# A change to a kernel

A Trainium2 kernel in raw Bass for eight cores. Each change is traced through the code before it is run; then its result is given, and at the end why.

## The inputs

From the reference program:

~~~python
D_MODEL = 1024
BATCH = 32
SEQ = 2048
DEPTH = 1
HEAD_DIM = 64
N_HEADS = D_MODEL // HEAD_DIM
N_HEADS_NA = N_HEADS // 2
N_HEADS_DIL = N_HEADS - N_HEADS_NA
GRID_W = 64
NA_ROWS_MAX = 8
NA_COLS = 16
DIL_PAIRS = ((128, 1), (512, 4), (2048, 16))
ROPE_THETA = 10000.0
N_GROUPS = 4
EXPERTS_PER_GROUP = 8
N_EXPERTS = N_GROUPS * EXPERTS_PER_GROUP
TOP_K_IN_GROUP = 2
D_EXPERT = 512
PLE_DIM = 256
EPS = 1e-6
NEG = -1e30
kernel_name = "hybrid_na_dilated_hiermoe_encoder"
def setup_inputs(seed: int = 0) -> dict:
    key = jax.random.key(seed)
    ks = jax.random.split(key, 23)
    f32 = jnp.float32
    D = D_MODEL
    na_w = N_HEADS_NA * HEAD_DIM
    dil_w = N_HEADS_DIL * HEAD_DIM
    def nrm(k, shape, sc):
        return sc * jax.random.normal(k, shape, f32)
    def gain(k, shape):
        return 1.0 + 0.05 * jax.random.normal(k, shape, f32)
    return {
        "x": nrm(ks[0], (BATCH, SEQ, D), 1.0),
        "p": nrm(ks[1], (DEPTH, BATCH, SEQ, PLE_DIM), 1.0),
        "g_attn": gain(ks[2], (DEPTH, D)),
        "w_qkv": nrm(ks[3], (DEPTH, D, 3 * D), D ** -0.5),
        "q_norm_na": gain(ks[4], (DEPTH, HEAD_DIM)),
        "k_norm_na": gain(ks[5], (DEPTH, HEAD_DIM)),
        "rpb_na": nrm(ks[6], (DEPTH, N_HEADS_NA, 2 * NA_ROWS_MAX - 1, 2 * NA_COLS - 1), 0.5),
        "q_norm_dil": gain(ks[7], (DEPTH, HEAD_DIM)),
        "k_norm_dil": gain(ks[8], (DEPTH, HEAD_DIM)),
        "g_out_na": gain(ks[9], (DEPTH, na_w)),
        "g_out_dil": gain(ks[10], (DEPTH, dil_w)),
        "w_o": nrm(ks[11], (DEPTH, D, D), D ** -0.5),
        "g_ffn": gain(ks[12], (DEPTH, D)),
        "w_router_group": nrm(ks[13], (DEPTH, D, N_GROUPS), D ** -0.5),
        "b_router_group": nrm(ks[14], (DEPTH, N_GROUPS), 0.01),
        "w_router_expert": nrm(ks[15], (DEPTH, N_GROUPS, D, EXPERTS_PER_GROUP), D ** -0.5),
        "b_router_expert": nrm(ks[16], (DEPTH, N_GROUPS, EXPERTS_PER_GROUP), 0.01),
        "w_exp_gate": nrm(ks[17], (DEPTH, N_EXPERTS, D, D_EXPERT), D ** -0.5),
        "w_exp_up": nrm(ks[18], (DEPTH, N_EXPERTS, D, D_EXPERT), D ** -0.5),
        "w_exp_down": nrm(ks[19], (DEPTH, N_EXPERTS, D_EXPERT, D), D_EXPERT ** -0.5),
        "g_ple": gain(ks[20], (DEPTH, D)),
        "w_ple_gate": nrm(ks[21], (DEPTH, D, D), D ** -0.5),
        "w_ple_proj": nrm(ks[22], (DEPTH, PLE_DIM, D), PLE_DIM ** -0.5),
    }
~~~

## The kernel

This version passes the check below. Parts that the changes do not touch are left out, as marked.

~~~python
import contextlib
import heapq
import numpy as np
import concourse.bass as bass
import concourse.mybir as mybir
from concourse.bass_utils import run_bass_kernel_spmd
F32 = mybir.dt.float32
BF16 = mybir.dt.bfloat16
U8 = mybir.dt.uint8
U32 = mybir.dt.uint32
ALU = mybir.AluOpType
AF = mybir.ActivationFunctionType
AX = mybir.AxisListType
S = 2048
D = 1024
NCORES = 8
EPS = 1e-6
NE = 32
MR = 576
MT = 5
NA_ = 7
NV = NE * NA_
SEM_EPOCH = 12000
BIG = 1e30
NEGB = -30000.0
class Alloc:
    def __init__(self, name, lo, hi):
        self.name = name
        self.lo = lo
        self.hi = hi
        self.over = []
        self.bufs = []
        self.uses = 0
        self.seen = {}
        self.written = -1
class Buf:
    def __init__(self, name="", alloc=None, excl=False):
        self.name = name
        self.alloc = alloc
        self.last_w = None
        self.pw = []
        self.readers = []
        self.excl = excl
# ... lines 44 to 48 left out
        if alloc is not None:
            alloc.bufs.append(self)
    def users(self):
        u = list(self.readers) + list(self.pw)
        if self.last_w is not None:
# ... lines 54 to 58 left out
        self.count = 0
        self.handle = None
class Tile:
    def __init__(self, pool, name):
        self.pool = pool
        self.buf = Buf(name, excl=True)
        self.buf.tile = self
# ... lines 66 to 69 left out
    def ap(self):
        b0 = self.pool.slots[self.slot]
        return self.pool.psall[:, 512 * b0:512 * (b0 + self.pool.width)]
class Pool:
    def __init__(self, psall, slots, width):
        self.psall = psall
# ... lines 76 to 80 left out
    def head(self):
        while self.next < len(self.order) and self.order[self.next].slot is not None:
# ... lines 83 to 86 left out
class Op:
    __slots__ = ("alts", "deps", "is_dma", "dsem", "nbytes", "prio", "idx", "eng", "fns", "start", "fin", "need_inc",
                 "sem", "val", "succ", "nd", "ts", "te", "first_of", "last_of", "ready", "know", "grp")
# ... lines 90 to 106 left out
class Prog:
    ENGS = ("pe", "act", "dve", "pool", "sp")
    def __init__(self, nc):
        self.nc = nc
        self.E = {"pe": nc.tensor, "act": nc.scalar, "dve": nc.vector, "pool": nc.gpsimd, "sp": nc.sync}
# ... lines 112 to 127 left out
    def op(self, alts, reads=(), writes=(), pwrites=(), dma=None, nbytes=0, prio=None, after=()):
        o = Op(alts, self.prio if prio is None else prio, len(self.ops))
        deps = o.deps
        reads = list(reads)
        writes = list(writes)
        for b in reads:
            if b.alloc is not None:
                assert b.written >= 0, f"{b.name} read before it is written"
                for ov in b.alloc.over:
                    assert ov.written < b.written, f"{b.name} read after {ov.name} was written over it"
# ... lines 138 to 195 left out
    def schedule(self, rate=285e3, lat=1.9):
# ... lines 197 to 219 left out
        left = len(ops)
# ... lines 221 to 233 left out
        while left:
# ... lines 235 to 274 left out
            for a in o.alts:
                ready[a[0]].remove(o)
                if a[0] == e:
                    al = a
# ... lines 279 to 305 left out
    def emit(self, stack, final):
# ... lines 307 to 329 left out
        for e in self.ENGS:
            for k in range(ep[e] + 1):
                handles[(e, k)] = stack.enter_context(nc.semaphore(f"s_{e}_{k}"))
        for s in self.dsems:
            if s.count:
                s.handle = stack.enter_context(nc.semaphore(f"d_{s.name}"))
# ... lines 336 to 368 left out
        for s in final:
            if s.count:
                self.E["sp"].wait_ge(s.handle, s.count)
        self.nwait = nwait
class Arena:
# ... lines 374 to 376 left out
        self.P = P
        self.top = 0
        self.peak = 0
    def alloc(self, shape, dtype, name="", bufs=1):
        isz = 2 if dtype == BF16 else 4
        n = int(np.prod(shape))
        size = (n * isz + 31) // 32 * 32
        off = self.top
        self.top += size
        self.peak = max(self.peak, self.top)
        assert self.top <= self.n, f"SBUF arena overflow at {name}: {self.top} > {self.n}"
        ap = self.t[:, off:off + n * isz].bitcast(dtype)
        if len(shape) == 2:
            ap = ap.rearrange("p (a b) -> p a b", a=shape[0])
        elif len(shape) == 3:
            ap = ap.rearrange("p (a b c) -> p a b c", a=shape[0], b=shape[1])
        al = self.P.alloc_reg(name, off, off + size)
        if bufs == 1:
            return ap, Buf(name, al)
        return ap, [Buf(f"{name}{i}", al) for i in range(bufs)]
# ... lines 397 to 430 left out
def _na_bias(rpb):
# ... lines 432 to 436 left out
    for R in range(4):
        kind = _na_kind(R)
        for blks, n, ms in _na_groups(R):
            vals = np.empty((8, 128, n), np.float32)
            for (I, J, r0, nr, c0, nc_, off) in blks:
# ... lines 442 to 446 left out
                ci = np.clip(kc - c + 15, 0, 30)
# ... lines 448 to 499 left out
def _rope_tables():
    half = 32
    inv = np.float32(10000.0) ** (-(np.arange(half, dtype=np.float32) / np.float32(half)))
    ang = np.arange(S, dtype=np.float32)[:, None] * inv[None, :].astype(np.float32)
# ... lines 504 to 507 left out
def _ck_layout():
    o = 0
    for n, w in (("ident", 128), ("wr", 288), ("brow", 36), ("gA", 8), ("gO", 8), ("gP", 8), ("gF", 8), ("m01", 1),
                 ("m2", 1), ("mneg", 1), ("pcol", 1), ("mhalf", 1), ("desc4", 4), ("desc32", 32), ("iota", NV), ("iotab", 128)):
# ... lines 512 to 515 left out
_CT = {"G4": (0, 512), "sel": (512, 64), "perm": (576, 128), "tri": (704, 128)}
_CT_N = 832
def _const_tables(inp):
# ... lines 519 to 525 left out
    wcat = np.concatenate([f("w_router_group")[0]] + [f("w_router_expert")[0][g] for g in range(4)], axis=1)
# ... lines 527 to 536 left out
    put("pcol", p[:, None])
    put("mhalf", -0.5)
    put("desc4", 4 - np.arange(4)[None, :])
    put("desc32", 32 - np.arange(32)[None, :])
    put("iota", np.arange(NV)[None, :])
    put("iotab", np.arange(128)[None, :])
    ct = np.zeros((128, _CT_N), np.float32)
    for gi, (qn, kn) in enumerate((("q_norm_na", "k_norm_na"), ("q_norm_dil", "k_norm_dil"))):
        for t, n in enumerate((qn, kn)):
            g = f(n).reshape(64)
            for h in range(2):
                for st in range(3):
                    rows = p[row == 4 * st + 2 * t + h]
                    c0 = (2 * gi + t) * 128 + 64 * h
                    ct[rows[:, None], c0 + np.arange(64)[None, :]] = g[None, :]
    for t in range(2):
        for h in range(2):
            for st in range(3):
                ct[64 * h:64 * h + 64, 512 + 32 * t + 4 * st + 2 * t + h] = 1.0
# ... lines 556 to 562 left out
def build_program(nseq=4, NT=7):
    nc = bass.Bass("TRN2", target_bir_lowering=False)
    def din(name, shape):
        return nc.dram_tensor(name, list(shape), F32, kind="ExternalInput").ap()
    def dscr(name, shape, dt):
        return nc.dram_tensor(name, list(shape), dt).ap()
    NCK = 16 * nseq
    NTOK = S * nseq
    x = din("x", [nseq, S, D])
    pin = din("p", [nseq, S, 256])
    w_qkv = din("w_qkv", [D, 3 * D])
    w_o = din("w_o", [D, D])
    w_eg = din("w_eg", [NE, D, 512])
    w_eu = din("w_eu", [NE, D, 512])
    w_ed = din("w_ed", [NE, 512, D])
    w_pg = din("w_pg", [D, D])
    w_pp = din("w_pp", [256, D])
    g_ffn = din("g_ffn", [1, D])
# ... lines 581 to 584 left out
    c_cos = din("c_cos", [128, S])
    c_sin = din("c_sin", [128, S])
    out = nc.dram_tensor("out", [nseq, S, D], F32, kind="ExternalOutput").ap()
    wqk_d = dscr("wqk_d", [8, 128, 2048], BF16)
    wv_d = dscr("wv_d", [128, 8, D], BF16)
    wo_d = dscr("wo_d", [128, 8, D], BF16)
    wpg_d = dscr("wpg_d", [128, 8, D], BF16)
    eb_d = dscr("eb_d", [4, 128, _NA_TOT], BF16)
    vna_d = [dscr(f"vna_d{i}", [S, 768], BF16) for i in range(2)]
    vdl_d = [dscr(f"vdl_d{i}", [4, S, 192], BF16) for i in range(2)]
    x1_d = dscr("x1_d", [NTOK, D], F32)
    h2_d = dscr("h2_d", [NTOK, D], BF16)
    NYR = NE * MR + NT * 128
    tab_d = dscr("tab_d", [128 * NV, 1], U32)
    y_d = dscr("y_d", [NYR, D], F32)
    wx_d = [dscr(f"wx_d{i}", [NE * 128, 4096], BF16) for i in range(3)]
    P = Prog(nc)
    P.tiles = []
    stack = contextlib.ExitStack()
# ... lines 604 to 609 stand in the diff
    def ptile(pool, name=""):
        t = pool.tile(name)
        P.tiles.append(t)
        return t
    DP = "dve"
    FS, FO = 70.0, 0.0
    def d_act(n, small=0.15):
        return small + 0.00084 * n
    def d_dve(n, slow=False):
        return 0.14 + (0.00107 if slow else 0.00055) * n
    def d_pool(n):
        return 0.12 + 0.0021 * n
    def pe(fns, dur, r, w, prio=None):
        return P.op([("pe", dur, fns)], r, w, prio=prio)
    def V(tile, lo=0, hi=None, pat=None, bf=False, rows=None, **kw):
        def f():
            a = tile.ap()
            if bf:
                a = a.bitcast(BF16)
            a = a[:, lo:hi] if rows is None else a[rows, lo:hi]
            return a.rearrange(pat, **kw) if pat else a
        return f
    def trs(t, src, n, idn, bf):
        def one(k):
            o = V(t, k * 128, (k + 1) * 128, bf=bf)
            return lambda e: e.transpose(o(), src(k), idn)
        return [one(k) for k in range(n)]
    def mm(o, l, rh, st, sp):
        return lambda e: e.matmul(o() if callable(o) else o, lhsT=l, rhs=rh, start=st, stop=sp, skip_group_check=True)
    def act(o, i, func, r, w, n, prio=None, **kw):
        return P.op([("act", d_act(n), [lambda e: e.activation(out=R_(o), in_=R_(i), func=func, **kw)])], r, w,
# ... lines 641 to 643 left out
    def tt(o, a, b, opx, r, w, n, slow=True, eng="dve", prio=None):
        f = [lambda e: e.tensor_tensor(out=R_(o), in0=R_(a), in1=R_(b), op=opx)]
        alts = []
        if "dve" in eng:
            alts.append(("dve", d_dve(n, slow), f))
        if "pool" in eng:
            alts.append(("pool", d_pool(n), f))
        return P.op(alts, r, w, prio=prio)
    def square(o, a, r, w, n):
        return P.op([("dve", d_dve(n), [lambda e: e.tensor_tensor(out=o, in0=a, in1=a, op=ALU.mult)]),
                     ("act", d_act(n), [lambda e: e.activation(out=o, in_=a, func=AF.Square)])], r, w)
    def ts(o, a, s1, s2, op0, op1, r, w, n, slow=True, eng="dve", prio=None):
        if s2 is None:
            f = [lambda e: e.tensor_scalar(out=R_(o), in0=R_(a), scalar1=s1, scalar2=None, op0=op0)]
        else:
            f = [lambda e: e.tensor_scalar(out=R_(o), in0=R_(a), scalar1=s1, scalar2=s2, op0=op0, op1=op1)]
        alts = []
        if "dve" in eng:
            alts.append(("dve", d_dve(n, slow), f))
        if "pool" in eng:
            alts.append(("pool", 0.12 + 0.001 * n, f))
        return P.op(alts, r, w, prio=prio)
    def stt(o, a, sc, b, op0, op1, r, w, n, prio=None):
        return P.op([("dve", 0.14 + 0.00118 * n, [lambda e: e.scalar_tensor_tensor(
            out=R_(o), in0=R_(a), scalar=sc, in1=R_(b), op0=op0, op1=op1)])], r, w, prio=prio)
    def cp(o, i, r, w, n, eng="act dve", slow=True, prio=None):
        alts = []
        if "dve" in eng:
            alts.append(("dve", d_dve(n, slow), [lambda e: e.tensor_copy(out=R_(o), in_=R_(i))]))
        if "act" in eng:
            alts.append(("act", d_act(n), [lambda e: e.copy(out=R_(o), in_=R_(i))]))
        if "pool" in eng:
            alts.append(("pool", 0.12 + 0.001 * n, [lambda e: e.tensor_copy(out=R_(o), in_=R_(i))]))
        return P.op(alts, r, w, prio=prio)
    def red(o, i, opx, r, w, n, prio=None):
        return P.op([("dve", d_dve(n, True), [lambda e: e.tensor_reduce(out=R_(o), in_=R_(i), axis=AX.X, op=opx)])],
                    r, w, prio=prio)
    def recip(o, i, r, w, n, prio=None):
        return P.op([("dve", 0.07 + 0.0066 * n, [lambda e: e.reciprocal(out=R_(o), in_=R_(i))])], r, w, prio=prio)
    def gsem(b):
        if b.gsem is None:
            b.gsem = P.sem("g_" + b.name)
        return b.gsem
    def load(o, i, r, w, nbytes, eng="sp", prio=None, after=(), pw=()):
        b = (list(w) + list(pw))[0]
        if eng == "pool":
            lsem = gsem(b)
        else:
            if b.lsem is None:
                b.lsem = P.sem("l_" + b.name)
            lsem = b.lsem
        return P.op([(eng, 0.07 if eng == "sp" else 0.95, [lambda e: e.dma_start(out=o, in_=i)])], r, w, pw,
                    dma=lsem, nbytes=nbytes, prio=prio, after=after)
    def store(o, i, src, pw, nbytes, eng="sp", prio=None):
        if src.ssem is None:
            src.ssem = P.sem("s_" + src.name)
        return P.op([(eng, 0.07, [lambda e: e.dma_start(out=o, in_=i)])], [src], [], pw, dma=src.ssem, nbytes=nbytes,
                    prio=prio)
    def gather(o, src, ix, r, w, nbytes, prio=None):
        return P.op([("pool", 1.25, [lambda e: e.indirect_dma_start(
            out=o, out_offset=None, in_=src, in_offset=bass.IndirectOffsetOnAxis(ap=ix, axis=0))])], r, w,
            dma=gsem(w[0]), nbytes=nbytes, prio=prio)
    ck, bCK = ar.alloc([_CK_N], F32, "ck")
    def C(n):
        o, w = _CK[n]
        return ck[:, o:o + w]
    ident_f = C("ident")
    Wr = C("wr").rearrange("p (k j) -> p k j", j=36)
    ident_b, bIb = ar.alloc([128], BF16, "identb")
    perm_b, bPerm = ar.alloc([128], BF16, "permb")
    tri_b, bTri = ar.alloc([128], BF16, "trib")
    ones_b, bOnes = ar.alloc([128], BF16, "onesb")
    sel_b, bSel = ar.alloc([64], BF16, "selb")
# ... lines 717 to 724 stand in the diff
    Tix, bTix = ar.alloc([NV], U32, "tix")
    Ttl, bTtl = ar.alloc([NT], U32, "ttl")
    Wia, bWia = ar.alloc([NT], U32, "wia")
    six = [ar.alloc([NCK], U32, f"six{k}") for k in range(2)]
    rs_t = [[ar.alloc([16], F32, f"rs{i}_{j}") for j in range(2)] for i in range(2)]
    sm, bSm = ar.alloc([64], F32, "sm", bufs=16)
    persist = ar.top
    dW = {n: Buf(n) for n in [f"wqk{i}" for i in range(8)] + ["wv", "wo", "wpg", "h2d", "yd", "tab"]}
    for i in range(3):
        dW[f"wx{i}"] = Buf(f"wx{i}")
    bEBd = [Buf(f"ebd{i}") for i in range(4)]
    bX1d = [Buf(f"x1d{i}") for i in range(NCK)]
    xT, bXT = ar.alloc([8, S], BF16, "xT", bufs=16)
    oT_lo = ar.top
    oT = ar.t[:, oT_lo:oT_lo + 8 * S * 2].bitcast(BF16).rearrange("p (a b) -> p a b", a=8)
    bOT = []
    for i in range(8):
        bOT += ar.alloc([S], BF16, f"oT{i}", bufs=4)[1]
    csT, bCS = ar.alloc([2, S], BF16, "cs", bufs=2)
    mk, bMk = ar.alloc([_MK_TOT], BF16, "mask")
    wo_lo = ar.top
    EBk = [ar.alloc([2, _NA_LEN[k]], BF16, f"eb{k}") for k in range(3)]
    abr = ar.ring(2, [2, 512], BF16, "ab")
    assert ar.top <= wo_lo + 16384
    ar.top = wo_lo
    Wo = ar.t[:, wo_lo:wo_lo + 16384].bitcast(BF16).rearrange("p (a b) -> p a b", a=8)
    bWo = [ar.alloc([4, D], BF16, f"Wo{i}")[1] for i in range(2)]
    base_T = ar.top
# ... lines 753 to 755 left out
    QK[2] = ar.alloc([2, S], BF16, "QK2", bufs=8)
    lnr = ar.ring(1, [512], F32, "lnr")
    hir = ar.ring(1, [512], BF16, "hi")
    in_hi = ar.top
    QK[0] = ar.alloc([2, S], BF16, "QK0", bufs=8)
    QK[1] = ar.alloc([2, S], BF16, "QK1", bufs=8)
# ... lines 762 to 767 left out
    def vslot(i):
        v_lo = ar.top
# ... lines 770 to 774 left out
        ar.top = v_lo
        v1 = ar.alloc([16, 192], BF16, f"v1_{i}")
        v2 = ar.alloc([16, 192], BF16, f"v2_{i}")
        v3 = ar.alloc([16, 192], BF16, f"v3_{i}")
        Vreg[i] = (vn, vm, v1, v2, v3)
# ... lines 780 to 783 left out
    sqo = [ar.alloc([S], BF16, "sqo", bufs=4)]
    T_hi = ar.top
    ar.top = base_T
    xs = ar.ring(3, [D], F32, "xs")
    xb = ar.ring(2, [D], BF16, "xb")
    Wvn, bWvn = ar.alloc([8, 512], BF16, "wvn")
    vst = ar.ring(2, [4, 192], BF16, "vsn")
    assert ar.top <= in_hi, (ar.top, in_hi)
    ar.top = vlo[1]
    xr = ar.ring(4, [D], F32, "xr")
    x1T = ar.ring(2, [8, 128], F32, "x1T")
    h2 = ar.ring(2, [D], BF16, "h2")
    CUT = 10
    Lg, bL = ar.alloc([16, 36], F32, "Lg", bufs=2)
    assert ar.top <= T_hi, (ar.top, T_hi)
    ar.top = oT_lo + 4 * 4096
    def route_set(n):
        return dict(rsm=ar.alloc([24, n], F32, "rsm", bufs=24), Mb=ar.alloc([32 * n], BF16, "Mb"),
                    rt=ar.ring(5, [n, 32], F32, "rt"), t4=ar.alloc([n, 4], F32, "t4"),
                    tku=ar.alloc([n], U32, "tku"), ixs=[ar.alloc([n], U32, f"ixs{k}_{n}") for k in range(2)])
    RS = [route_set(16)]
    Lr, bLr = ar.alloc([16, 36], F32, "Lr")
    assert ar.top <= oT_lo + 32768
    ar.top = base_T
    RS += [route_set(CUT), route_set(16 - CUT)]
    assert ar.top <= in_hi, (ar.top, in_hi)
    ar.peak = max(ar.peak, T_hi)
    build_program.mem = (persist, base_T, in_hi, T_hi, ar.n)
    assert T_hi <= ar.n, (T_hi, ar.n)
    load(ck, c_keep, [], [bCK], 128 * 4 * _CK_N)
    load(gfb, g_ffn[0:1, :].to_broadcast([128, D]), [], [bGf], 128 * 4096)
    ar.top = oT_lo
    ctmp, bCt = ar.alloc([_CT_N], F32, "ctmp")
    load(ctmp, c_tmp, [], [bCt], 128 * 4 * _CT_N)
    cp(ident_b, ident_f, [bCK], [bIb], 128, "dve")
    cp(perm_b, ctmp[:, 576:704], [bCt], [bPerm], 128, "dve")
    cp(tri_b, ctmp[:, 704:832], [bCt], [bTri], 128, "dve")
    cp(sel_b, ctmp[:, 512:576], [bCt], [bSel], 64, "dve")
    P.op([("pool", 0.2, [lambda e: e.memset(ones_b, 1.0)])], [], [bOnes])
# ... lines 823 to 825 left out
    ts(tokf, C("iota")[:, 0:16], 128.0, C("pcol"), ALU.mult, ALU.add, [bCK], [bTokf], 16)
    G4 = ctmp[:, 0:512].rearrange("p (g f) -> p g f", g=4)
    for g in (0, 2):
        ts(G4[:, g, :], G4[:, g, :], 0.125, None, ALU.mult, None, [bCt], [bCt], 128)
    ghi, bGhi = ar.alloc([4, 128], BF16, "ghi")
    glo, bGlo = ar.alloc([4, 128], F32, "glo")
    cp(ghi, G4, [bCt], [bGhi], 512, "dve")
    tt(glo, G4, ghi, ALU.subtract, [bCt, bGhi], [bGlo], 512)
    ts(glo, glo, C("m2"), None, ALU.mult, None, [bGlo, bCK], [bGlo], 512)
    stt(bcs_b, ghi, C("m01"), glo, ALU.mult, ALU.add, [bGhi, bGlo, bCK], [bBcs], 512)
    tt(Wr, Wr, C("gF").unsqueeze(2).to_broadcast([128, 8, 36]), ALU.mult, [bCK], [bCK], 288)
    assert ar.top <= oT_lo + 2 * 4096
    ar.top = oT_lo + 2 * 4096
# ... lines 839 to 841 left out
    ar.top = oT_lo + 6 * 4096
# ... lines 843 to 847 left out
    def prep_piece(src, col, gain, dst, bd, after=(), only=None, into=None, eng="dve"):
# ... lines 849 to 863 left out
    def prep_eb(pair):
        st = 988
        n = _NA_TOT // st
        def job(q):
            def f(after=()):
                for q_, first in ((q - 1, False), (q, True)):
                    if not 0 <= q_ < n:
                        continue
                    a, b = q_ * st, (q_ + 1) * st
                    f, bf = est_[q_ % 2]
                    g, bg = esb_[q_ % 2]
                    if first:
                        load(f, c_bias[pair][:, a:b], [], [bf], 512 * st, after=after)
                    else:
                        act(g, f, AF.Exp, [bf], [bg], st)
                        store(eb_d[pair][:, a:b], g, bg, [bEBd[pair]], 256 * st)
# ... lines 880 to 890 left out
    def precast(n, after):
        for _ in range(n):
            if not pcq:
                return
            wi, e, src, kk = pcq.pop(0)
# ... lines 896 to 926 left out
        P.prio = 1000 * s
# ... lines 928 to 954 left out
        def f():
            v, bv = vsd[c % 2]
            t = ptile(pM, "v")
            pe([mm(V(t), xT[:, k, c * 128:(c + 1) * 128], Wvd[k // 4][0][:, k % 4, :], k == 0, k == 7)
                for k in range(8)], 1.73, [bXT[c], Wvd[0][1], Wvd[1][1]], [t.buf])
            vw = v.rearrange("p g (t f) -> p g t f", t=3)[:, :, 0::2, :]
            cp(vw, V(t, pat="p (g t f) -> p g t f", g=4, t=2), [t.buf], [bv], 512)
            store(vdl_d[s % 2][:, c * 128:(c + 1) * 128, :].rearrange("g t f -> t g f"), v, bv, [bVD], 265000)
# ... lines 963 to 966 left out
    def proj_steps(s, i):
# ... lines 968 to 976 left out
        def project(t, nb):
            def f():
                pt = ptile(pM, "pj")
                pe([mm(V(pt), w[:, t, k, :], xT[:, k, nb * 512:(nb + 1) * 512], k == 0, k == 7) for k in range(8)],
                   1.73, [bw] + bXT[4 * nb:4 * nb + 4], [pt.buf])
                src = V(pt)
                if na and t == 1:
                    dst, bd = natk(nb), bK[nb]
                    src = V(pt, pat="p (i J j) -> p i J j", i=8, J=4)
                elif na:
                    dst, bd = QT[:, nb * 512:(nb + 1) * 512], bQ[nb]
                elif t == 1:
                    dst, bd = KT[:, nb * 512:(nb + 1) * 512], bK[nb]
                else:
                    dst, bd = rawq[nb]
                raws[(t, nb)] = (dst, bd)
                cp(dst, src, [pt.buf], [bd], 512)
                q, bq = sqr[4 * t + nb]
                if na and t == 1:
                    qv = q.rearrange("p (i J j) -> p i J j", i=8, J=4)
                else:
                    qv = q
                square(qv, dst, [bd], [bq], 512)
# ... lines 1000 to 1014 left out
        def normed(t, nb):
            def f():
                hl, bhl = hlr[i % 2]
                dst, bd = raws[(t, nb)]
                pt = ptile(pM, "bc")
                pe([mm(V(pt), bcs_b[32 * nb:32 * nb + 32, 2 * (0 if na else 1) + t, :], hl[32 * nb:32 * nb + 32, :],
                       True, True)], 0.217, [bhl, bBcs], [pt.buf])
                if na:
                    src = V(pt)
                    if t == 1:
                        src = V(pt, pat="p (i J j) -> p i J j", i=8, J=4)
                    tt(dst, dst, src, ALU.mult, [bd, pt.buf], [bd], 512)
                    return
                m = 4 * t + nb
                ab, bab = abr[m % 2]
                tt(dst, dst, V(pt), ALU.mult, [bd, pt.buf], [bd], 512)
                cs = slice(nb * 512, (nb + 1) * 512)
                tt(ab, dst.unsqueeze(1).to_broadcast([128, 2, 512]), csT[:, :, cs], ALU.mult, [bd] + bCS, [bab], 1024,
                   slow=False, eng=DP)
                rp = ptile(pM, "rp")
                pe([mm(V(rp), ident_b, ab[:, 0, :], True, False), mm(V(rp), perm_b, ab[:, 1, :], False, True)], 0.434,
                   [bab, bIb, bPerm], [rp.buf])
                if t == 1:
                    cp(KT[:, cs], V(rp), [rp.buf], [bK[nb]], 512)
                else:
                    dq = QT.rearrange("p (c r a) -> p c r a", c=4, r=4)[:, :, :, 32 * nb:32 * nb + 32]
                    cp(dq, V(rp, pat="p (a r c) -> p c r a", r=4, c=4), [rp.buf], bQ, 512)
# ... lines 1042 to 1044 left out
    def v_load(s, i, bVN, bVD):
        vn, vm, v1, v2, v3 = Vreg[(i // 2) % 2 if i < 4 else i % 2]
# ... lines 1047 to 1049 left out
        else:
            src = vdl_d[s % 2][i - 4]
# ... lines 1052 to 1056 left out
    def attention(s, i, steps, bVN, bVD, pc):
# ... lines 1058 to 1061 left out
        vn, vm, v1, v2, v3 = Vreg[(i // 2) % 2 if i < 4 else i % 2]
# ... lines 1063 to 1065 left out
        for u in range(4):
# ... lines 1067 to 1123 left out
            for g, (bl, n, mask, bm, bqk_, bvv) in enumerate(groups):
                P.prio = prio + 25.0 * g / ng
                st = ptile(pS, "S")
                fns = []
# ... lines 1128 to 1153 left out
                fns = []
# ... lines 1155 to 1183 left out
        P.prio = 1000 * s + 100 * (i + 1) + 101
        t = ptile(pM, "go")
        fns = []
# ... lines 1187 to 1203 left out
    def out_proj(s, c0, c1):
        (rsa, brsa), (rsb, brsb) = rs_t[s % 2]
        for r in range(c0, c1):
# ... lines 1207 to 1211 left out
            for k0, rs, brs in ((0, rsa, brsa), (4, rsb, brsb)):
                t = ptile(pS, "wo")
                fns = []
# ... lines 1215 to 1245 left out
        P.prio = 1000 * s + 939
        cp(Lr, Lg, bL, [bLr], 576, "dve", slow=False)
    def routing(s, c0, c1, R, Lr, bLr):
# ... lines 1249 to 1254 left out
        def s1(i):
# ... lines 1256 to 1287 left out
        w1, bw1 = RT["w1"]
        w2, bw2 = RT["w2"]
# ... lines 1290 to 1326 left out
    def scatter(r, R, after=()):
        tku, bTku = R["tku"]
        for k in range(2):
            ix, bix = R["ixs"][k]
            P.op([("pool", 1.25, [(lambda ix, r: lambda e: e.indirect_dma_start(
                out=tab_d, out_offset=bass.IndirectOffsetOnAxis(ap=ix[:, r:r + 1], axis=0), in_=tku[:, r:r + 1],
                in_offset=None, bounds_check=bnd, oob_is_err=False))(ix, r)])], [bix, bTku], [],
# ... lines 1334 to 1348 left out
    def eb_load(i):
        for k in range(3):
            e_, be = EBk[k]
            load(e_.rearrange("p h q -> p (h q)"), eb_d[i][:, _NA_OFF[k]:_NA_OFF[k] + 2 * _NA_LEN[k]], [bEBd[i]], [be],
                 512 * _NA_LEN[k])
    for s in range(nseq):
        bVN, bVD = vbufs[s]
        if s == 0:
# ... lines 1357 to 1379 left out
            kw = dict(only=1, eng="pool")
# ... lines 1381 to 1384 left out
        P.prio = 1000 * s + 10
# ... lines 1386 to 1399 left out
        P.prio = 1000 * s + 20
# ... lines 1401 to 1449 left out
    P.prio = 1000 * nseq
    ar.top = persist
# ... lines 1452 to 1468 left out
    ar.peak = max(ar.peak, ar.top)
# ... lines 1470 to 1490 left out
    def expert(W, bW, rows, nt, ntile, orows):
# ... lines 1492 to 1509 left out
        for f in range(4):
            for b in range(nb):
                cs = slice(b * bl, (b + 1) * bl)
                t = ptile(pS, "gu")
                fns = [mm(V(t, 0, bl), wg[:, k, f * 128:(f + 1) * 128], hT[:, k, cs], k == 0, k == 7) for k in range(8)]
# ... lines 1515 to 1540 left out
    def main_rows(e):
        def rows(a, dst, bd):
            n = min(128, MR - 128 * a)
            c = NA_ * e + a
            gather(dst[0:n], h2_d, Tix[0:n, c:c + 1], [bTix, dW["h2d"]], [bd], 2048 * n)
        return rows
    def part_store(o, i, src, nbytes, j):
        key = f"sp{j}"
        if not hasattr(src, key):
            setattr(src, key, P.sem(f"{src.name}_{key}"))
        P.op([("sp", 0.07, [lambda e: e.dma_start(out=o, in_=i)])], [src], [], [dW["yd"]], dma=getattr(src, key),
             nbytes=nbytes)
    def main_out(e):
        def f(a, y, by):
            o = e * MR + 128 * a
            if a < MT - 1:
                store(y_d[o:o + 128, :], y, by, [dW["yd"]], 1 << 19)
            else:
                for hb in range(2):
                    part_store(y_d[o:o + 64, 512 * hb:512 * hb + 512], y[64 * hb:64 * hb + 64, 0:512], by, 1 << 17, hb)
        return f
    def tail_out(g):
        def f(a, y, by):
            o = NE * MR + 128 * g
            part_store(y_d[o:o + 64, :], y[64:128, :], by, 1 << 18, 0)
            part_store(y_d[o + 64:o + 128, :], y[0:64, :], by, 1 << 18, 1)
        return f
    def tail_rows(g):
        def rows(a, dst, bd):
            gather(dst, h2_d, Ttl[:, g:g + 1], [bTtl, dW["h2d"]], [bd], 1 << 18)
        return rows
    for k in range(2):
        P.prio = 1000 * nseq - 1
        wload(k)
    for k, (e, g) in enumerate(order):
        P.prio = 1000 * nseq + 10 * k
# ... lines 1577 to 1580 left out
        if g is None:
            expert(W, bW, main_rows(e), MR, MT, main_out(e))
        else:
            expert(W, bW, tail_rows(g), 128, 1, tail_out(g))
        if e == 0:
            P.prio = 1000 * nseq + 15
            f5c = lambda i, w=64: f5[:, i, 0:w]
            cnt2 = f5c(0).rearrange("p (e a) -> p e a", a=2)
            for a in range(2):
                ts(cnt2[:, :, a], base_t, MR + 128.0 * a, None, ALU.is_gt, None, [bBase], [bf5[0]], 32)
            src = 0
            sh = 1
            while sh < 64:
                d = 1 + (src == 1)
                cp(f5c(d)[:, 0:sh], f5c(src)[:, 0:sh], [bf5[src]], [bf5[d]], 32, "dve")
                tt(f5c(d)[:, sh:64], f5c(src)[:, sh:64], f5c(src)[:, 0:64 - sh], ALU.add, [bf5[src]], [bf5[d]], 64)
                src = d
                sh *= 2
            pos, bpos = f5c(3), bf5[3]
            tt(pos, f5c(src), f5c(0), ALU.subtract, [bf5[src], bf5[0]], [bpos], 64)
            ts(f5c(4), pos, float(NT), None, ALU.is_lt, None, [bpos], [bf5[4]], 64)
            tt(f5c(4), f5c(4), f5c(0), ALU.mult, [bf5[4], bf5[0]], [bf5[4]], 64)
            ts(f5c(5), f5c(4), -1000.0, 1000.0, ALU.mult, ALU.add, [bf5[4]], [bf5[5]], 64)
            tt(pos, pos, f5c(4), ALU.mult, [bpos, bf5[4]], [bpos], 64)
            tt(pos, pos, f5c(5), ALU.add, [bpos, bf5[5]], [bpos], 64)
            tt(f3, C("iota")[:, 0:NT].unsqueeze(2).to_broadcast([128, NT, 64]),
               pos.unsqueeze(1).to_broadcast([128, NT, 64]), ALU.is_equal, [bCK, bpos], [bf3], 64 * NT)
            ev = f5c(6).rearrange("p (e a) -> p e a", a=2)
            cp(ev, C("iota")[:, 0:32].unsqueeze(2).to_broadcast([128, 32, 2]), [bCK], [bf5[6]], 64, "dve")
            tt(f4, f3, f5c(6).unsqueeze(1).to_broadcast([128, NT, 64]), ALU.mult, [bf3, bf5[6]], [bf4], 64 * NT)
            red(f5c(7, NT), f4, ALU.add, [bf4], [bf5[7]], 64 * NT)
            ts(f5c(20, NT), f5c(7, NT), 128.0, C("pcol"), ALU.mult, ALU.add, [bf5[7], bCK], [bf5[20]], NT)
            cp(Wia, f5c(20, NT), [bf5[20]], [bWia], NT, "dve")
            for hb in range(2):
                h = slice(64 * hb, 64 * hb + 64)
                cp(f5[h, 8, 0:64].rearrange("p (e a) -> p e a", a=2),
                   Tlo[h].rearrange("p (e a) -> p e a", a=NA_)[:, :, MT - hb:MT - hb + 2], [bTlo], [bf5[8]], 64, "dve")
            tt(f4, f3, f5c(8).unsqueeze(1).to_broadcast([128, NT, 64]), ALU.mult, [bf3, bf5[8]], [bf4], 64 * NT)
            red(f5c(9, NT), f4, ALU.add, [bf4], [bf5[9]], 64 * NT)
            cp(Ttl, f5c(9, NT), [bf5[9]], [bTtl], NT, "dve")
            posv = pos.rearrange("p (e a) -> p e a", a=2)
            M0, M1 = float(MR), MR + 128.0
            for k in range(2):
                rk, brk = RT[f"rk{k + 1}"]
                ee, bee = RT[f"e{k + 1}"]
                ww, bww = RT[f"w{k + 1}"]
                c_ = lambda i: f5[:, 10 + i, 0:NCK]
                bc_ = lambda i: bf5[10 + i]
                tt(f1, C("iota")[:, 0:32].unsqueeze(1).to_broadcast([128, NCK, 32]),
                   ee.unsqueeze(2).to_broadcast([128, NCK, 32]), ALU.is_equal, [bCK, bee], [bf1], 32 * NCK)
                for a in range(2):
                    tt(f2, f1, posv[:, :, a].unsqueeze(1).to_broadcast([128, NCK, 32]), ALU.mult, [bf1, bpos], [bf2],
                       32 * NCK)
                    red(c_(a), f2, ALU.add, [bf2], [bc_(a)], 32 * NCK)
                ts(c_(2), rk, M0, None, ALU.is_ge, None, [brk], [bc_(2)], NCK)
                ts(c_(3), rk, M1, None, ALU.is_ge, None, [brk], [bc_(3)], NCK)
                tt(c_(1), c_(1), c_(0), ALU.subtract, [bc_(1), bc_(0)], [bc_(1)], NCK)
                tt(c_(1), c_(1), c_(3), ALU.mult, [bc_(1), bc_(3)], [bc_(1)], NCK)
                tt(c_(0), c_(0), c_(1), ALU.add, [bc_(0), bc_(1)], [bc_(0)], NCK)
                ts(c_(4), c_(0), float(NT), None, ALU.is_lt, None, [bc_(0)], [bc_(4)], NCK)
                ts(c_(5), rk, M1 + 128.0, None, ALU.is_lt, None, [brk], [bc_(5)], NCK)
                tt(c_(4), c_(4), c_(5), ALU.mult, [bc_(4), bc_(5)], [bc_(4)], NCK)
                ts(c_(5), c_(4), -1.0, 1.0, ALU.mult, ALU.add, [bc_(4)], [bc_(5)], NCK)
                tt(c_(5), c_(5), c_(2), ALU.mult, [bc_(5), bc_(2)], [bc_(5)], NCK)
                ts(c_(5), c_(5), -1.0, 1.0, ALU.mult, ALU.add, [bc_(5)], [bc_(5)], NCK)
                stt(c_(6), ee, M0, rk, ALU.mult, ALU.add, [bee, brk], [bc_(6)], NCK)
                stt(c_(7), c_(0), 128.0, rk, ALU.mult, ALU.add, [bc_(0), brk], [bc_(7)], NCK)
                stt(c_(7), c_(3), -128.0, c_(7), ALU.mult, ALU.add, [bc_(3), bc_(7)], [bc_(7)], NCK)
                ts(c_(7), c_(7), NE * M0 - M0, None, ALU.add, None, [bc_(7)], [bc_(7)], NCK)
                tt(c_(7), c_(7), c_(6), ALU.subtract, [bc_(7), bc_(6)], [bc_(7)], NCK)
                tt(c_(7), c_(7), c_(2), ALU.mult, [bc_(7), bc_(2)], [bc_(7)], NCK)
# ... lines 1652 to 1658 stand in the diff
    ar.top = max(ar.top, B_hi)
    Wpg, bWpg = ar.alloc([8, D], BF16, "wpg")
    ar.top = persist
    y1r = ar.ring(4, [D], F32, "y1")
    y2r = ar.ring(4, [D], F32, "y2")
    plr = ar.ring(3, [256], BF16, "pl")
    pTr = ar.ring(3, [2, 128], BF16, "pT")
    xbr = ar.ring(2, [D], BF16, "xb2")
    xTr = ar.ring(2, [8, 128], BF16, "x2T")
    sgr = ar.ring(2, [D], F32, "sg")
    outr = ar.ring(3, [D], F32, "ot")
    assert ar.top <= F_lo
    ar.peak = max(ar.peak, ar.top)
    P.prio = 1000 * nseq + 500
    load(Wpg, wpg_d, [dW["wpg"]], [bWpg], 2 << 20)
    load(Wpp, w_pp.rearrange("(k p) n -> p k n", p=128), [], [bWpp], 1 << 20, eng="pool")
    for m in range(NCK):
        P.prio = 1000 * nseq + 510 + m
# ... lines 1677 to 1686 left out
        load(x2, x1_d[m * 128:(m + 1) * 128, :], [bX1d[m]], [bx2], 1 << 19)
        load(pl, pin[s].rearrange("(a r) j -> r a j", r=16)[r], [], [bpl], 1 << 17, eng="pool")
        gather(y1, y_d, six[0][0][:, m:m + 1], [six[0][1], dW["yd"]], [by1], 1 << 19)
        gather(y2, y_d, six[1][0][:, m:m + 1], [six[1][1], dW["yd"]], [by2], 1 << 19)
        stt(x2, y1, RT["w1"][0][:, m:m + 1], x2, ALU.mult, ALU.add, [by1, bx2, RT["w1"][1]], [bx2], 1024)
        stt(x2, y2, RT["w2"][0][:, m:m + 1], x2, ALU.mult, ALU.add, [by2, bx2, RT["w2"][1]], [bx2], 1024)
        q = 8 + m % 4
        sv = sm[:, 4 * q:4 * q + 1]
        act(sg, x2, AF.Square, [bx2], [bsg, bSm[q]], 1300, accum_out=sv)
        rv = sm[:, 4 * q + 2:4 * q + 3]
        rstd(q)
        cp(xb2, x2, [bx2], [bxb2], 1024, "pool act")
        t = ptile(pM, "ct")
        pe(trs(t, (lambda b_: lambda k: b_[:, k * 128:(k + 1) * 128])(xb2), 8, ident_b, True), 0.45, [bxb2, bIb],
           [t.buf])
        cp(xT2, V(t, pat="p (k q) -> p k q", bf=True, k=8), [t.buf], [bxT2], 1024)
        t = ptile(pM, "cp")
        pe(trs(t, (lambda b_: lambda k: b_[:, k * 128:(k + 1) * 128])(pl), 2, ident_b, True), 0.12, [bpl, bIb],
           [t.buf])
        cp(pT, V(t, 0, 256, "p (k q) -> p k q", bf=True, k=2), [t.buf], [bpT], 256)
        t = ptile(pS, "cg")
        pe([mm(V(t, 512 * hb, 512 * hb + 512), xT2[:, k, :],
               Wpg[:, k, 512 * hb:512 * hb + 512], k == 0, k == 7) for hb in range(2) for k in range(8)], 3.46,
           [bxT2, bWpg], [t.buf])
        act(sg, V(t), AF.Sigmoid, [t.buf, bSm[q]], [bsg], 1100, scale=rv)
        for hb in range(2):
            hs = slice(512 * hb, 512 * hb + 512)
            t = ptile(pV, "cq")
            pe([mm(V(t), pT[:, k, :], Wpp[:, k, hs], k == 0, k == 1) for k in range(2)], 0.44,
               [bpT, bWpp], [t.buf])
            tt(ot[:, hs], V(t), sg[:, hs], ALU.mult, [t.buf, bsg], [bot], 512)
        tt(ot, ot, x2, ALU.add, [bot, bx2], [bot], 1024, eng=DP)
# ... lines 1719 to 1724 stand in the diff
def _host_inputs(inp, nseq, ncores):
    f32 = lambda a: np.ascontiguousarray(np.asarray(a, dtype=np.float32))
    ck, ct = _const_tables(inp)
    cos, sin = _rope_tables()
    shared = {
        "w_qkv": f32(inp["w_qkv"][0]),
        "w_o": f32(inp["w_o"][0]),
        "w_eg": f32(inp["w_exp_gate"][0]),
        "w_eu": f32(inp["w_exp_up"][0]),
        "w_ed": f32(inp["w_exp_down"][0]),
        "w_pg": f32(inp["w_ple_gate"][0]),
        "w_pp": f32(inp["w_ple_proj"][0]),
        "g_ffn": f32(inp["g_ffn"]).reshape(1, D),
        "c_keep": ck,
        "c_tmp": ct,
        "c_bias": _na_bias(f32(inp["rpb_na"])[0]),
        "c_mask": _dil_masks(),
        "c_cos": cos,
# ... lines 1743 to 1747 left out
    for i in range(ncores):
        m = dict(shared)
        m["x"] = xs[i * nseq:(i + 1) * nseq]
        m["p"] = ps_[i * nseq:(i + 1) * nseq]
        maps.append(m)
    return maps
def kernel(**inputs):
    B = np.asarray(inputs["x"]).shape[0]
    nseq = B // NCORES
    nc = build_program(nseq=nseq)
    maps = _host_inputs(inputs, nseq, NCORES)
    res = run_bass_kernel_spmd(nc, maps, core_ids=list(range(NCORES)))
    outs = [np.asarray(r["out"], dtype=np.float32) for r in res.results]
    return np.concatenate(outs, axis=0)
~~~

## The check

Each version is built for the chip and then run in the instruction-level simulator with its race detector on. The run must end, and the outputs must be finite and agree with the reference within bounds. A version can fail by a data race, a semaphore race, a deadlock, NaN or inf, wrong values, a read of memory that it has not written, or a refusal by the build. The simulator fills memory that was never written with NaN and refuses most reads of bytes that still belong to an earlier tile.

## Change 1, to the kernel above

~~~diff
--- before.py
+++ after.py
@@ -604,6 +604,7 @@
     ar = Arena(nc, P, stack, 207 * 1024)
     bnd = stack.enter_context(nc.gpsimd.register("bnd"))
     nc.gpsimd.reg_mov(bnd, 128 * NV - 1)
+    left = {e: stack.enter_context(P.E[e].register(f"left_{e}")) for e in P.ENGS}
     psall = stack.enter_context(nc.psum_tensor("psall", [128, 4096], F32))[:, :]
     pS = Pool(psall, [0, 2], 2)
     pM = pV = Pool(psall, [4, 5, 6, 7], 1)
@@ -717,8 +718,10 @@
     bcs_b, bBcs = ar.alloc([4, 128], BF16, "bcsb")
     gfb, bGf = ar.alloc([D], F32, "gfb")
     RT = {}
-    for n in ("rk1", "rk2", "e1", "e2", "w1", "w2"):
+    for n in ("rk1", "rk2", "e1", "e2", "w1", "w2", "v1", "v2"):
         RT[n] = ar.alloc([NCK], F32, n)
+    left_t, bLeft = ar.alloc([4], F32, "left")
+    flag, bFlag = ar.alloc([1], U32, "flag")
     base_t, bBase = ar.alloc([32], F32, "base")
     Tlo, bTlo = ar.alloc([NV], F32, "tlo")
     tokf, bTokf = ar.alloc([16], F32, "tokf")
@@ -1652,7 +1655,19 @@
                 tt(c_(7), c_(7), c_(6), ALU.add, [bc_(7), bc_(6)], [bc_(7)], NCK)
                 tt(c_(7), c_(7), c_(5), ALU.mult, [bc_(7), bc_(5)], [bc_(7)], NCK)
                 cp(six[k][0], c_(7), [bc_(7)], [six[k][1]], NCK, "dve")
+                vv, bvv = RT[f"v{k + 1}"]
+                ts(c_(8), c_(5), -1.0, 1.0, ALU.mult, ALU.add, [bc_(5)], [bc_(8)], NCK)
+                tt(vv, ww, c_(8), ALU.mult, [bww, bc_(8)], [bvv], NCK)
+                red(left_t[:, k:k + 1], c_(8), ALU.add, [bc_(8)], [bLeft], NCK)
                 tt(ww, ww, c_(5), ALU.mult, [bww, bc_(5)], [bww], NCK)
+            tt(left_t[:, 2:3], left_t[:, 0:1], left_t[:, 1:2], ALU.add, [bLeft], [bLeft], 1)
+            left_b, bLb = left_t[:, 3:4].bitcast(BF16)[:, 0:1], bLeft
+            cp(left_b, left_t[:, 2:3], [bLeft], [bLb], 1, "dve")
+            t = ptile(pM, "left")
+            pe([mm(V(t, 0, 1), ones_b, left_b, True, True)], 0.1, [bOnes, bLb], [t.buf])
+            cp(flag, V(t, 0, 1), [t.buf], [bFlag], 1, "dve")
+            for e_ in P.ENGS:
+                P.op([(e_, 0.2, [(lambda r: lambda e: e.load(r, flag[0:1, 0:1], bass_reorder=False))(left[e_])])], [bFlag], [])
     ar.top = F_lo
     x2r = ar.ring(4, [D], F32, "x2")
     Wpp, bWpp = ar.alloc([2, D], BF16, "wpp")
@@ -1719,6 +1734,133 @@
         store(out[s].rearrange("(a r) d -> r a d", r=16)[r], ot, bot, [], 1 << 19)
     P.schedule()
     P.emit(stack, [outr[i][1].ssem for i in range(3)])
+    ar.top = persist
+    al = lambda shape, dt, n: ar.alloc(shape, dt, n)[0]
+    cf = al([8], F32, "o_cf")
+    ci = al([8], U32, "o_ci")
+    oh = al([NCK], F32, "o_oh")
+    ot_ = al([NCK], F32, "o_ot")
+    s6 = [al([NCK], F32, f"o_s{k}") for k in range(2)]
+    sel = al([8], F32, "o_sel")
+    h2c = al([D], BF16, "o_h2")
+    hTc = al([8, 128], BF16, "o_hT")
+    x2c = al([D], F32, "o_x2")
+    yc = [al([D], F32, f"o_y{k}") for k in range(2)]
+    plf = al([256], F32, "o_plf")
+    plb = al([256], BF16, "o_plb")
+    pTc = al([2, 128], BF16, "o_pT")
+    wc = [al([4096], BF16, f"o_w{k}") for k in range(3)]
+    slc = al([128], BF16, "o_sl")
+    aTc = al([4, 128], BF16, "o_aT")
+    xbc = al([D], BF16, "o_xb")
+    sgc = al([D], F32, "o_sg")
+    Wpg2 = al([8, D], BF16, "o_wpg")
+    Wpp2 = al([2, D], BF16, "o_wpp")
+    osem = [nc.alloc_semaphore(f"osem{i}") for i in range(6)]
+    o0 = osem[1].num
+    assert [h.num for h in osem[1:]] == list(range(o0, o0 + 5))
+    V_, G_, A_, T_ = nc.vector, nc.gpsimd, nc.scalar, nc.tensor
+    def step(e, *fns):
+        for i, f in enumerate(fns):
+            if i and e is not T_:
+                e.drain()
+            f()
+        nc.all_engine_barrier()
+    def moves(*fns):
+        for h, f in zip(osem[1:], fns):
+            f().then_inc(h, 16)
+        for h, f in zip(osem[1:], fns):
+            G_.wait_ge(h, 16)
+        G_.dma_reset(range(o0, o0 + 5))
+        G_.sem_clear(range(o0, o0 + 5))
+        nc.all_engine_barrier()
+    def fetch(o, src, ix):
+        return lambda: G_.indirect_dma_start(out=o, out_offset=None, in_=src,
+                                             in_offset=bass.IndirectOffsetOnAxis(ap=ix, axis=0))
+    def vts(o, i, s1, s2, op0, op1):
+        kw = {} if op1 is None else dict(op1=op1)
+        return lambda: V_.tensor_scalar(out=o, in0=i, scalar1=s1, scalar2=s2, op0=op0, **kw)
+    def vtt(o, a, b, op):
+        return lambda: V_.tensor_tensor(out=o, in0=a, in1=b, op=op)
+    def vcp(o, i):
+        return lambda: V_.tensor_copy(out=o, in_=i)
+    def vstt(o, a, sc, b, op0, op1):
+        return lambda: V_.scalar_tensor_tensor(out=o, in0=a, scalar=sc, in1=b, op0=op0, op1=op1)
+    def tmm(o, l, r, st, sp):
+        return lambda: T_.matmul(o, lhsT=l, rhs=r, start=st, stop=sp, skip_group_check=True)
+    def ttr(o, i):
+        return lambda: T_.transpose(o, i, ident_b)
+    ps = lambda b, n=512: psall[:, 512 * b:512 * b + n]
+    psb = lambda b: psall[:, 512 * b:512 * b + 512].bitcast(BF16)
+    pcol = C("pcol")
+    flat = lambda a: a.rearrange("s t j -> (s t) j")
+    regs = bass.RegisterHandles([left[e] for e in P.ENGS])
+    with nc.If(nc.snap(regs, min_val=0, max_val=4 * S * 2) > 0):
+        nc.all_engine_barrier()
+        nc.sync.dma_start(out=Wpg2, in_=wpg_d).then_inc(osem[0], 16)
+        nc.sync.wait_ge(osem[0], 16)
+        moves(lambda: G_.dma_start(out=Wpp2, in_=w_pp.rearrange("(k p) n -> p k n", p=128)))
+        step(V_, vcp(s6[0], six[0][0]), vcp(s6[1], six[1][0]), lambda: V_.memset(cf[:, 0:1], 0.0))
+        with nc.Fori(0, NCK):
+            nc.all_engine_barrier()
+            fns = [vts(cf[:, 1:2], cf[:, 0:1], 128.0, pcol, ALU.mult, ALU.add),
+                   vcp(ci[:, 0:1], cf[:, 1:2]),
+                   vts(cf[:, 2:3], pcol, 16.0, cf[:, 0:1], ALU.mult, ALU.add)]
+            for j in range(1, nseq):
+                fns += [vts(cf[:, 3:4], cf[:, 0:1], 16.0 * j, 2032.0, ALU.is_ge, ALU.mult),
+                        vtt(cf[:, 2:3], cf[:, 2:3], cf[:, 3:4], ALU.add)]
+            fns += [vcp(ci[:, 1:2], cf[:, 2:3]),
+                    vts(oh, C("iota")[:, 0:NCK], cf[:, 0:1], None, ALU.is_equal, None)]
+            for j, a in enumerate([RT[n][0] for n in ("w1", "w2", "v1", "v2", "e1", "e2")] + s6):
+                fns += [vtt(ot_, oh, a, ALU.mult),
+                        (lambda j: lambda: V_.tensor_reduce(out=sel[:, j:j + 1], in_=ot_, axis=AX.X, op=ALU.add))(j)]
+            fns += [vcp(ci[:, 2:4], sel[:, 6:8]), lambda: V_.memset(cf[:, 4:5], 0.0)]
+            step(V_, *fns)
+            moves(fetch(h2c, h2_d, ci[:, 0:1]), fetch(x2c, x1_d, ci[:, 0:1]), fetch(yc[0], y_d, ci[:, 2:3]),
+                  fetch(yc[1], y_d, ci[:, 3:4]), fetch(plf, flat(pin), ci[:, 1:2]))
+            step(V_, vcp(plb, plf), *[vstt(x2c, yc[k], sel[:, k:k + 1], x2c, ALU.mult, ALU.add) for k in range(2)])
+            step(T_, *[ttr(psb(0)[:, 128 * k:128 * k + 128], h2c[:, 128 * k:128 * k + 128]) for k in range(8)],
+                 *[ttr(psb(1)[:, 128 * k:128 * k + 128], plb[:, 128 * k:128 * k + 128]) for k in range(2)])
+            step(V_, vcp(hTc, psb(0).rearrange("p (k q) -> p k q", k=8)),
+                 vcp(pTc, psb(1)[:, 0:256].rearrange("p (k q) -> p k q", k=2)))
+            with nc.Fori(0, NE):
+                nc.all_engine_barrier()
+                step(V_, vts(cf[:, 5:6], cf[:, 4:5], 128.0, pcol, ALU.mult, ALU.add), vcp(ci[:, 4:5], cf[:, 5:6]),
+                     vts(cf[:, 6:7], sel[:, 4:5], cf[:, 4:5], sel[:, 2:3], ALU.is_equal, ALU.mult),
+                     vts(cf[:, 7:8], sel[:, 5:6], cf[:, 4:5], sel[:, 3:4], ALU.is_equal, ALU.mult),
+                     vtt(cf[:, 6:7], cf[:, 6:7], cf[:, 7:8], ALU.add),
+                     vts(cf[:, 4:5], cf[:, 4:5], 1.0, None, ALU.add, None))
+                moves(*[fetch(wc[k], wx_d[k], ci[:, 4:5]) for k in range(3)])
+                wgc = [wc[k].rearrange("p (k f) -> p k f", k=8) for k in range(2)]
+                wdc = wc[2].rearrange("p (f d) -> p f d", f=4)
+                for f in range(4):
+                    step(T_, *[tmm(ps(2 + m, 128), wgc[m][:, k, 128 * f:128 * f + 128], hTc[:, k, :], k == 0, k == 7)
+                               for m in range(2) for k in range(8)])
+                    step(A_, lambda: A_.activation(out=slc, in_=ps(2, 128), func=AF.Silu))
+                    step(V_, vtt(aTc[:, f, :], ps(3, 128), slc, ALU.mult))
+                step(T_, *[tmm(ps(4 + hb), aTc[:, f, :], wdc[:, f, 512 * hb:512 * hb + 512], f == 0, f == 3)
+                           for hb in range(2) for f in range(4)])
+                step(V_, *[vstt(x2c[:, 512 * hb:512 * hb + 512], ps(4 + hb), cf[:, 6:7],
+                                x2c[:, 512 * hb:512 * hb + 512], ALU.mult, ALU.add) for hb in range(2)])
+            nc.all_engine_barrier()
+            step(A_, lambda: A_.activation(out=sgc, in_=x2c, func=AF.Square, accum_out=sm[:, 0:1]))
+            step(G_, lambda: G_.tensor_scalar(out=sm[:, 2:3], in0=sm[:, 0:1], scalar1=1.0 / D, scalar2=EPS,
+                                              op0=ALU.mult, op1=ALU.add),
+                 lambda: G_.tensor_tensor(out=sm[:, 2:3], in0=sm[:, 2:3], in1=C("mhalf"), op=ALU.pow))
+            step(V_, vcp(xbc, x2c))
+            step(T_, *[ttr(psb(0)[:, 128 * k:128 * k + 128], xbc[:, 128 * k:128 * k + 128]) for k in range(8)])
+            step(V_, vcp(hTc, psb(0).rearrange("p (k q) -> p k q", k=8)))
+            step(T_, *[tmm(ps(2 + hb), hTc[:, k, :], Wpg2[:, k, 512 * hb:512 * hb + 512], k == 0, k == 7)
+                       for hb in range(2) for k in range(8)],
+                 *[tmm(ps(4 + hb), pTc[:, k, :], Wpp2[:, k, 512 * hb:512 * hb + 512], k == 0, k == 1)
+                   for hb in range(2) for k in range(2)])
+            step(A_, lambda: A_.activation(out=sgc, in_=psall[:, 1024:2048], func=AF.Sigmoid, scale=sm[:, 2:3]))
+            step(V_, vtt(sgc, psall[:, 2048:3072], sgc, ALU.mult), vtt(x2c, x2c, sgc, ALU.add),
+                 vts(cf[:, 0:1], cf[:, 0:1], 1.0, None, ALU.add, None))
+            moves(lambda: G_.indirect_dma_start(
+                out=flat(out), out_offset=bass.IndirectOffsetOnAxis(ap=ci[:, 1:2], axis=0), in_=x2c, in_offset=None))
+        nc.all_engine_barrier()
+    nc.end_ifs()
     build_program.info = dict(nops=len(P.ops), nwait=P.nwait, nsem=P.nsem, peak=ar.peak, makespan=P.makespan)
     build_program.prog = P
     return nc
~~~

### Trace

1. Hunks in order.
 - Hunk 1: `left`, one register per engine in `P.ENGS`, beside `bnd`.
 - Hunk 2: `RT` gains `v1`, `v2` ([NCK] F32 each). New `left_t` ([4] F32) and `flag` ([1] U32), allocated before `persist`.
 - Hunk 3: in the `e == 0` block, `v1`/`v2`, a count in `left_t`, one `pM` tile "left", a matmul by `ones_b`, `flag`, and five register loads.
 - Hunk 4: after `P.emit`, a second arena layout from `persist`, six semaphores `osem`, and an `If` holding a loop of NCK trips with an inner loop of NE trips.

2. Space. The persistent part grows by 2·256 + 32 + 32 = 576 bytes for NCK = 64. The unchanged total cannot be formed from the printed lines.
 The late layout holds about 70 KiB: 3·8192 for `wc`, 16384 for `Wpg2`, four 4096 items in `x2c`, `yc` and `sgc`, 4096 for `Wpp2`, and small ones. It starts at `persist` with a 207 KiB limit. `alloc` asserts that limit, and nothing suggests it is reached.

3. Values of `v`. In the passing code `c_(5)` ends as the keep mask, since `cp(six[k][0], c_(7)...)` follows `tt(c_(7), c_(7), c_(5), ALU.mult...)`. The new `c_(8)` is 1 − keep.
 Its place is `f5[:, 18, 0:NCK]`. Index 20 is already used by `f5c(20, NT)`, so 18 exists.
 Is `ww` read before it is masked? `tt(vv, ww, c_(8)...)` stands before `tt(ww, ww, c_(5)...)`, and both name `bww`. The raw weight is taken; closed.

4. Count. `red(left_t[:, k:k + 1], ...)` writes columns 0 and 1 for k = 0, 1, and `tt` adds them into column 2. All three name `bLeft`, so they are ordered.
 `left_t[:, 3:4].bitcast(BF16)[:, 0:1]` is the first two bytes of column 3. The `cp` writes exactly those bytes before the matmul reads them, so no unwritten half is used.
 A partition holds at most 2·64 = 128 drops, exact in bf16. The sum over 128 partitions is at most 16384, the `max_val=4 * S * 2` of the snap.

5. PE operands. `ones_b` is [128,128] bf16 and `left_b` is [128,1] bf16. The output is one fp32 column of one bank, with start and stop both true. The Trainium skill's PSUM page says such a first matmul clears the bits and overwrites, so stale bits do not matter.
 `cp(flag, V(t, 0, 1), ...)` is a VectorE read of PSUM into SBUF as U32, which is legal. Only partition 0 is loaded.

6. Can the "left" tile block `pM`? `pM` hands out four one-bank slots through `head()`, so a later expert's tile could wait for it.
 The chain feeding "left" is DVE work on `base_t`, `rk`, `ee` and constants, all produced before the experts. The matmul waits for nothing that belongs to a later tile.
 Its one reader is the `flag` copy, after which the slot can be released. There is delay at most, no cycle.

7. Register loads. Each engine runs `e.load(r, flag[0:1, 0:1], bass_reorder=False)` with `[bFlag]` as a read, so the tracker puts the DVE copy before it. The inner lambda binds `r`, so each engine fills its own register.
 `flag` has no later writer in the scheduled program. In the late layout everything starts at `persist`, above `flag`.
 An "sp" op that is not a DMA is new in the printed lines. `Prog.ENGS` and `P.E` both hold "sp"; the emit body is left out.

8. Names. Python makes `sel`, `cf`, `ps`, `al`, `step` and similar names local to `build_program`. Are any read earlier under that name? The printed earlier lines use `sel_b`, `psall` and `ar`, not these. The scheduled lambdas have already run inside `P.emit` when the names are bound. In `Prog.schedule`, `left` is another function's local.

9. Entry to the `If`. SP waits for every semaphore in `final`, i.e. all output stores. Each engine tests its own register, all filled from the same word, so all five take one branch.
 Inside, `nc.all_engine_barrier()` comes first, so SP's wait orders all stores before the reuse of SBUF from `persist` and before the scatter into `out`. Loads and gathers of the main phase precede those stores by dependency.

10. Semaphores. `osem[0]` rises once to 16 and SP waits for 16. `moves` gives each DMA its own semaphore from `osem[1:]`, at most five.
 Pool waits for 16 on each, and only then runs `dma_reset` and `sem_clear` on `range(o0, o0 + 5)`, which is exactly `osem[1]` to `osem[5]` by the assert. Waiter, clearer and next issuer are all Pool, and a barrier follows. On the second trip values start at 0 again. One wait cannot be met by a different transfer's increment.

11. Loop by hand. m = 0: `ci[:,0]` = 0 + p, `cf[:,2]` = 16p, no 2032 added.
 m = 17: token 2176 + p, pin row 16p + 17 + 2032 = 2048 + 16p + 1. That is sequence 1, r = 1, matching `"(a r) d -> r a d"`.
 m = 63: 16p + 63 + 3·2032 = 6144 + 16p + 15, at most 8191. In bounds.
 Inner e = 0 and 31: weight rows 128e + p, last 4095 of 4096. `cf[:,4]` is zeroed per outer trip and raised last in the step, after its uses.

12. Arithmetic in the body. `x2c` gains `y1·w1` and `y2·w2`. A dropped entry has w = 0 and row index 0, so nothing is counted twice. Each expert adds with `v` where `e1` or `e2` equals e. Row scale, gate and projection repeat the main tail's formula.

13. Hardware rules in the body. VectorE ops take at most one PSUM tensor, e.g. `vtt(sgc, psall[:, 2048:3072], sgc, ...)`. GpSimd's compute instructions touch `sm` and constants only. The casting load of `w_pp` is issued from GpSimd, as the Trainium skill's DMA page requires.
 Matmul outputs are 512 columns in one bank. The eight transposes fill 1024 bf16, one bank.
 Is the same-engine read after write covered? That page's VectorE counterpart says pipeline order alone is not enough, but `step` puts `e.drain()` between functions and a barrier after the last.

14. Does the branch run? The passing code already gives right values with dropped weights zeroed, so the checked input probably drops few or none and the `If` is likely skipped. If it does run, steps 9 to 13 give corrected outputs.

15. Weighing. No certain fault was found. The riskiest new access is the five-engine read of `flag`, closed by `[bFlag]` in its `P.op`. What remains is builder behaviour around `If`, `Fori`, the semaphore and register budgets, and non-DMA "sp" ops, whose lines are left out. The forecast is a pass, with a build refusal as the next possibility.

Verdict before the run: it passes the check (chance of passing: 77 in 100).

### Result

The version passed the check. It also gave the right result on a Trainium2 chip.

## Why change 1 passed

A near version failed with a semaphore race:

~~~text
SemaphoreRace: Pool (I-30055) drains, which waits for semaphore $225  to reach 16, the software DGE's count for the DMAs it queued on it, but the semaphore is at 0 after being decremented or cleared by Pool (I-30046) without a dma_reset: on hardware Pool is still waiting (dma_reset the semaphore before clearing it).
~~~

From that version to this one (the hunks that bear on the fault; 5 others are left out):

~~~diff
--- before.py
+++ after.py
@@ -1757,5 +1757,7 @@
     Wpg2 = al([8, D], BF16, "o_wpg")
     Wpp2 = al([2, D], BF16, "o_wpp")
-    osem = nc.alloc_semaphore("osem")
+    osem = [nc.alloc_semaphore(f"osem{i}") for i in range(6)]
+    o0 = osem[1].num
+    assert [h.num for h in osem[1:]] == list(range(o0, o0 + 5))
     V_, G_, A_, T_ = nc.vector, nc.gpsimd, nc.scalar, nc.tensor
     def step(e, *fns):
@@ -1765,9 +1767,11 @@
             f()
         nc.all_engine_barrier()
-    def moves(e, *fns):
-        for f in fns:
-            f().then_inc(osem, 16)
-        e.wait_ge(osem, 16 * len(fns))
-        e.sem_clear(osem)
+    def moves(*fns):
+        for h, f in zip(osem[1:], fns):
+            f().then_inc(h, 16)
+        for h, f in zip(osem[1:], fns):
+            G_.wait_ge(h, 16)
+        G_.dma_reset(range(o0, o0 + 5))
+        G_.sem_clear(range(o0, o0 + 5))
         nc.all_engine_barrier()
     def fetch(o, src, ix):
@@ -1791,10 +1795,10 @@
     pcol = C("pcol")
     flat = lambda a: a.rearrange("s t j -> (s t) j")
-    regs = bass.RegisterHandles([left[e] for e in P.ENGS]) if hasattr(bass, "RegisterHandles") else [
-        left[e] for e in P.ENGS]
+    regs = bass.RegisterHandles([left[e] for e in P.ENGS])
     with nc.If(nc.snap(regs, min_val=0, max_val=4 * S * 2) > 0):
         nc.all_engine_barrier()
-        moves(nc.sync, lambda: nc.sync.dma_start(out=Wpg2, in_=wpg_d))
-        moves(G_, lambda: G_.dma_start(out=Wpp2, in_=w_pp.rearrange("(k p) n -> p k n", p=128)))
+        nc.sync.dma_start(out=Wpg2, in_=wpg_d).then_inc(osem[0], 16)
+        nc.sync.wait_ge(osem[0], 16)
+        moves(lambda: G_.dma_start(out=Wpp2, in_=w_pp.rearrange("(k p) n -> p k n", p=128)))
         step(V_, vcp(s6[0], six[0][0]), vcp(s6[1], six[1][0]), lambda: V_.memset(cf[:, 0:1], 0.0))
         with nc.Fori(0, NCK):
~~~

The riskiest place is the reuse of the software-DGE semaphores inside the two loops: `moves` runs once before the loops, twice in each outer trip and once in each inner trip, and each call must start from zero.

In the near version `moves` ended with `e.wait_ge(osem, 16 * len(fns))` and `e.sem_clear(osem)`. The wait was met, but the message states the deciding rule. Pool's software DGE keeps its own count for the DMAs queued on a semaphore. A clear without `dma_reset` leaves that count standing, so a later Pool drain still waits for 16 on a semaphore at 0. Pool drains do exist in this code, for example `e.drain()` between the two GpSimd functions of a `step`; which drain I-30055 is, the message does not say.

The passing version has `G_.dma_reset(range(o0, o0 + 5))` before `G_.sem_clear(range(o0, o0 + 5))`, both after Pool has waited for 16 on every semaphore used. The assert on `h.num` makes that range exactly `osem[1:]`. The SP load of `Wpg2` goes to `osem[0]`, outside the range; it rises once and is never cleared. In the near version that SP load shared the one semaphore with the Pool DMAs.

One semaphore per DMA in flight also follows the Trainium skill's DMA page.

The trace in hindsight. The forecast was right. Step 10 decided it: wait for 16 on each semaphore, `dma_reset`, then `sem_clear`, over exactly the five handles. It named the reset but did not say that the reset is what keeps a later Pool drain from waiting; the near version's message supplies that.

Step 13 is wrong in one detail: the gate and up matmuls write 128 columns each, not 512, though still within one bank. Step 14 was a guess that the branch is likely skipped. The passing result alone does not show whether it ran, but the near version's message reports a clear and a drain by Pool, and the only printed `sem_clear` is in `moves`, which is called only inside the `If`; that points to the branch having run there. Steps 2, 7 and 15 rested on left-out lines: the arena total, emission of a non-DMA "sp" op, and the builder's handling of `If` and `Fori`. The pass settles that the build accepts all three, and the chip run gave the right result.

To carry over. When hand-written code clears a semaphore to reuse it for DMAs issued from Pool, check that a `dma_reset` of that semaphore stands between the completed wait and the clear, and that its range covers every semaphore those DMAs use.
